# A change to a kernel

A Trainium2 kernel in raw Bass. Each change is traced through the code before it is run; then its result is given, and at the end why.

## The inputs

From the reference program:

~~~python
D_MODEL = 1024
BATCH = 1
SEQ = 256
DEPTH = 2
GRID_W = 64
CTX_LEN = 256
CHUNK = 128
A_GROUPS = 4
A_W = D_MODEL // 2
A_GROUP_DIM = A_W // A_GROUPS
B_HEAD_DIM = 64
B_W = D_MODEL // 2
B_HEADS = B_W // B_HEAD_DIM
WIN_H = 8
WIN_W = 16
MIX_IN = 2 * A_W + 3 * B_W
MIX_OUT = A_W + B_W
CONV_K = 31
CONV_W = D_MODEL
FFN = 4 * D_MODEL
N_EVEN = (DEPTH + 1) // 2
N_ODD = DEPTH // 2
EPS = 1e-6
NEG = -1e30
DEPTH_2 = 1
HEAD_DIM = 64
MOBA_HEADS = 8
DSA_HEADS = 8
N_HEADS = MOBA_HEADS + DSA_HEADS
MIX_WIDTH = N_HEADS * HEAD_DIM
MOBA_WIDTH = MOBA_HEADS * HEAD_DIM
DSA_WIDTH = DSA_HEADS * HEAD_DIM
MOBA_BLOCK = 256
MOBA_TOPK = 3
IDX_HEADS = 4
IDX_DIM = 64
DSA_TOPK_MAX = 256
N_BUCKETS = 32
MAX_DISTANCE = 4096
PEER_HEADS = 8
PEER_NKEYS = 128
PEER_EXPERTS = PEER_NKEYS * PEER_NKEYS
PEER_DKEY = 256
PEER_TOPK = 16
Q_CHUNK = 128
T_CHUNK = 128
PROJ_WIDTH = 3 * MOBA_WIDTH + 3 * DSA_WIDTH + IDX_HEADS * IDX_DIM + IDX_DIM + IDX_HEADS
_drawn_inputs = setup_inputs
def setup_inputs(seed=0):
    out = dict(first_inputs(seed))
    for name, value in second_inputs(seed + 1).items():
        if name != "x":
            out[name + "_2"] = value
    return out
def setup_inputs(seed=0):
    import zlib
    import numpy as np
    out = dict(_drawn_inputs(seed))
    spreads = {}
    factors = {'ln_v_g': 5.24,
     'b_sp': 2.967,
     'rpb': 8.0,
     'b_pw1': 8.0,
     'b_dw': 6.36,
     'ln_c_g': 4.646,
     'ln_c_b': 8.0,
     'b_pw2': 7.309,
     'b_ada_2': 3.113,
     'norm_attn_2': 6.692,
     'norm_ffn_2': 6.301,
     'norm_final_2': 2.798}
    for name, (base, spread) in spreads.items():
        noise = np.random.default_rng([zlib.crc32(name.encode()), seed]).standard_normal(out[name].shape)
        drawn = base * np.exp(spread * noise) if base else spread * noise
        out[name] = __import__('jax').numpy.asarray(drawn.astype(out[name].dtype))
    for name, factor in factors.items():
        out[name] = (out[name] * factor).astype(out[name].dtype)
    return out
~~~

## The kernel

This version passes the check below. Parts that the changes do not touch are left out, as marked.

~~~python
from contextlib import ExitStack
import concourse.bass as bass
from concourse import mybir
F32 = mybir.dt.float32
F32R = mybir.dt.float32r
U32 = mybir.dt.uint32
ALU = mybir.AluOpType
ACT = mybir.ActivationFunctionType
AX = mybir.AxisListType
NEG = -1e30
GONE = -3e38
EPS = 1e-6
SLOTS = 3
SPLITS = 3
COLS = [("c", 8), ("cc", 8), ("c2", 8), ("bm0", 48), ("bm1", 48), ("bm2", 48), ("ng", 32), ("lng", 4),
        ("bpw1", 16), ("wdw", 248), ("bdw", 8), ("lcg", 8), ("lcb", 8), ("bpw2", 8), ("na", 8), ("nf", 8), ("fg", 8)]
class Engine:
    def __init__(self, name, eng, sem):
        self.name, self.eng, self.sem, self.n, self.seen = name, eng, sem, 0, {}
    def wait(self, *marks):
        for m in marks:
            if m is None:
                continue
            if isinstance(m, list):
                self.wait(*m)
                continue
            key, sem, v = m
            if self.seen.get(key, 0) < v:
                self.eng.wait_ge(sem, v)
                self.seen[key] = v
    def did(self, ins):
        self.n += 1
        ins.then_inc(self.sem, 1)
        return (self.name, self.sem, self.n)
class Place:
    def __init__(self, ap, name=None, sem=None):
        self.ap, self.name, self.sem, self.n, self.free, self.here = ap, name, sem, 0, [], None
class Rota:
    def __init__(self, places):
        self.places, self.at = places, -1
    def next(self):
        self.at = (self.at + 1) % len(self.places)
        return self.places[self.at]
def program(nc, A, out):
    ctx = ExitStack()
    with ctx:
        def sb(name, shape, dt=F32):
            return ctx.enter_context(nc.sbuf_tensor(name, shape, dt))
        def sem(name):
            return ctx.enter_context(nc.semaphore(name))
        PE = Engine("pe", nc.tensor, sem("s_pe"))
        V = Engine("v", nc.vector, sem("s_v"))
        S = Engine("s", nc.scalar, sem("s_s"))
        G = Engine("g", nc.gpsimd, sem("s_g"))
        SP = Engine("sp", nc.sync, None)
        te, ve, se, ge = nc.tensor, nc.vector, nc.scalar, nc.gpsimd
# ... lines 57 to 59 left out
        HID = sb("HID", [128, 7168])
# ... lines 61 to 73 left out
        M = sb("M", [128, 4, 48])
# ... lines 75 to 80 left out
        def esb(name, shape, dt=F32):
            return early.enter_context(nc.sbuf_tensor(name, shape, dt))
        hH, hL = esb("hH", [128, 8, 256], F32R), esb("hL", [128, 8, 256], F32R)
        XB = esb("XB", [128, 4096], F32R)
        XH = XB[:, 0:2048].rearrange("p (k t) -> p k t", k=8)
        XL = XB[:, 2048:4096].rearrange("p (k t) -> p k t", k=8)
        WB = esb("WB", [128, SPLITS, 2, 1024], F32R)
        ring = esb("ring", [128, SLOTS, 4096])
        def f(ap):
            return ap.bitcast(F32)
        col, at = {}, 0
# ... lines 92 to 94 left out
        banks = [ctx.enter_context(nc.psum_tensor(f"ps{i}", [128, 512], F32)) for i in range(8)]
# ... lines 96 to 98 left out
        def bank():
            return (psum4 if use4[0] else psum6).next()
        OB = B8[6:]
        slots = Rota([Place(ring[:, i, :], f"slot{i}", sem(f"s_slot{i}")) for i in range(SLOTS)])
        n_once = [0]
        def once(dst, src, eng=SP, *marks):
            n_once[0] += 1
            s = sem(f"s_once{n_once[0]}")
            eng.wait(*marks)
            eng.eng.dma_start(dst, src).then_inc(s, 16)
            return (f"once{n_once[0]}", s, 16)
        def load(src):
            p = slots.next()
            SP.wait(*p.free)
            p.n += 16
            nc.sync.dma_start(p.ap, src).then_inc(p.sem, 16)
            p.here = (p.name, p.sem, p.n)
            p.free = []
            return p
# ... lines 118 to 144 left out
        plan = [(name, i, kind, u) for name, i, kind in plan for u in range(4)]
        splits = Rota([Place(WB[:, i, :, :]) for i in range(SPLITS)])
        ready, slot, pool_helps = [], [None], [True]
        def split_next():
            name, i, kind, u = plan.pop(0)
            if u == 0:
                slot[0] = load(A[name][i])
            w = slot[0]
            p = splits.next()
            if kind == "toks":
                src, shape = w.ap[:, 1024 * u:1024 * u + 1024], lambda x: x
            elif kind == "rows":
                src, shape = w.ap.rearrange("p (k c) -> p k c", k=8)[:, :, 128 * u:128 * u + 128], \
                    lambda x: x.rearrange("p (k c) -> p k c", k=8)
            else:
                src, shape = w.ap.rearrange("p (k c) -> p k c", k=4)[:, :, 256 * u:256 * u + 256], \
                    lambda x: x.rearrange("p (k c) -> p k c", k=4)
            hi, lo = p.ap[:, 0, :], p.ap[:, 1, :]
            S.wait(w.here, *p.free)
            t = S.did(se.activation(shape(hi), src, ACT.Copy))
            E = G if u == 3 and pool_helps[0] else V
            E.wait(w.here, t, *p.free)
            t = E.did(E.eng.tensor_tensor(shape(lo), src, f(shape(hi)), ALU.subtract))
            w.free.append(t)
            ready.append((name, u, hi, lo, t, p))
        def take(name):
            while len(ready) < SPLITS and plan:
                split_next()
            got = ready.pop(0)
            assert got[0] == name
            PE.wait(got[4])
            return got[2], got[3], got[5]
        for b in range(4):
            w = load(A["wm0"][b])
            p = bank()
            PE.wait(m_sc[0], m_sc[1], w.here, *p.free)
            for m in range(4):
                for kt in range(8):
                    mm = te.matmul(p.ap[:, 2 * m:2 * m + 2], w.ap[:, kt * 512 + m * 128:kt * 512 + m * 128 + 128],
                                   sc3[:, 0:2, kt], start=(kt == 0), stop=(kt == 7))
            t = PE.did(mm)
            w.free = [t]
            V.wait(t, m_cols)
            pv = p.ap[:, 0:8].rearrange("p (m c) -> p c m", c=2)
            t1 = V.did(ve.tensor_tensor(M[:, 0, 4 * b:4 * b + 4], pv[:, 0, :], col["bm0"][:, 4 * b:4 * b + 4], ALU.add))
            t2 = V.did(ve.tensor_tensor(M[:, 3, 4 * b:4 * b + 4], pv[:, 1, :], col["bm0"][:, 4 * b:4 * b + 4], ALU.add))
            p.free = [t1, t2]
            m_M0 = t2
        m_M = {}
        acc_free = [None, None]
        def mod_units():
            na = 0
            for layer, src, sci, cgs in ((0, "um0", 0, range(2, 6)), (1, "um1", 0, range(6)), (2, "um2", 2, range(6))):
                for ci, cg in enumerate(cgs):
                    a, na = na % 2, na + 1
                    for kp in range(2):
                        w = load(A[src][ci * 2 + kp])
                        V.wait(w.here, m_sc[sci])
                        for k4 in range(4):
                            kt = 4 * kp + k4
                            wk = w.ap[:, k4 * 1024:k4 * 1024 + 1024]
                            if kt == 0:
                                V.wait(acc_free[a])
                                t = V.did(ve.tensor_scalar(acc[:, a, :], wk, sc3[:, sci, 0:1], None, ALU.mult))
                            else:
                                V.wait(t)
                                t = V.did(ve.scalar_tensor_tensor(out=acc[:, a, :], in0=wk, scalar=sc3[:, sci, kt:kt + 1],
                                                                  in1=acc[:, a, :], op0=ALU.mult, op1=ALU.add))
                        w.free = [t]
                        if kp == 0:
                            yield
                    p = bank()
                    PE.wait(t, m_ones, *p.free)
                    for j in range(8):
                        mm = te.matmul(p.ap[:, j:j + 1], acc[:, a, j * 128:j * 128 + 128], ones[:, 0:1], start=True, stop=True)
                    t = PE.did(mm)
                    acc_free[a] = t
                    V.wait(t)
                    t = V.did(ve.tensor_tensor(M[:, layer, 8 * cg:8 * cg + 8], p.ap[:, 0:8],
                                               col[f"bm{layer}"][:, 8 * cg:8 * cg + 8], ALU.add))
                    p.free = [t]
                    m_M[(layer, cg)] = t
                    if layer == 2 and cg == 5:
                        for half in range(2):
                            c = slice(half * 512, half * 512 + 512)
                            p = bank()
                            PE.wait(m_ones, *p.free)
                            t = PE.did(te.matmul(p.ap[:, :], ones[:], acc[:, a, c], start=True, stop=True))
                            V.wait(t, m_g2b)
                            t = V.did(ve.tensor_tensor(g2row[:, c], p.ap[:, :], g2row[:, c], ALU.add))
                            p.free = [t]
                            m_g2row.append(t)
                    yield
        m_g2b = once(g2row[:], A["g2b"].partition_broadcast(128), S)
        m_g2row = []
        units = mod_units()
        def mods(n=1):
            for _ in range(n):
                next(units, None)
        nb = [0]
        def rstd(p, scale=1.0):
            i = nb[0] % 2
            nb[0] += 1
            r = rr[:, i, :]
            t = V.did(ve.tensor_scalar(r, p.ap[:, 0:256], scale, EPS, ALU.mult, ALU.add))
            p.free = [t]
            S.wait(t)
            t = S.did(se.activation(r, r, ACT.Sqrt))
            V.wait(t)
            t = V.did(ve.reciprocal(r, r))
            return r, t
        sq_free = []
        def moments(src, marks):
            p = bank()
            S.wait(sq_free)
            for kt in range(8):
                S.wait(marks[kt])
                t = S.did(se.activation(sq[:, kt, :], src[:, kt, :], ACT.Square))
                PE.wait(t, m_onesn, *(p.free if kt == 0 else []))
                mm = te.matmul(p.ap[:, 0:256], onesn[:], sq[:, kt, :], start=(kt == 0), stop=(kt == 7))
            V.wait(PE.did(mm))
            return p
        def norm(src, marks, a, m_a, b, m_b, hi, lo):
            r, t = rstd(moments(src, marks))
            V.wait(t, m_a)
            out_marks = []
            for kt in range(8):
                t = V.did(ve.scalar_tensor_tensor(out=sq[:, kt, :], in0=src[:, kt, :], scalar=a[:, kt:kt + 1],
                                                  in1=r, op0=ALU.mult, op1=ALU.mult))
                S.wait(t, m_b)
                t1 = S.did(se.activation(hi[:, kt, :], sq[:, kt, :], ACT.Identity, bias=b[:, kt:kt + 1]))
                V.wait(t1, t)
                out_marks.append(V.did(ve.scalar_tensor_tensor(out=lo[:, kt, :], in0=sq[:, kt, :], scalar=b[:, kt:kt + 1],
                                                               in1=f(hi[:, kt, :]), op0=ALU.add, op1=ALU.subtract)))
            sq_free[:] = [t1, out_marks[-1]]
            return out_marks
        def norm_plain(src, marks, a, dst):
            r, t = rstd(moments(src, marks))
            V.wait(t)
            return [V.did(ve.scalar_tensor_tensor(out=dst[:, kt, :], in0=src[:, kt, :], scalar=a[:, kt:kt + 1],
                                                  in1=r, op0=ALU.mult, op1=ALU.mult)) for kt in range(8)]
        na = [0]
        def affine(layer, half, g, mark):
            i = na[0] % 6
            na[0] += 1
            V.wait(mark)
            t = V.did(ve.scalar_tensor_tensor(out=ab[:, i, :], in0=M[:, layer, 24 * half + 8:24 * half + 16], scalar=1.0,
                                              in1=g, op0=ALU.add, op1=ALU.mult))
            return ab[:, i, :], t, M[:, layer, 24 * half:24 * half + 8]
        def rows_of(name, outs, tiles=4):
            for m in range(tiles):
                wh, wl, place = take(name)
                for hi, lo, marks, use in outs:
                    p = bank()
                    PE.wait(*p.free)
                    for kt in range(8):
                        PE.wait(marks[kt])
                        c = slice(kt * 128, kt * 128 + 128)
                        te.matmul(p.ap[:, 0:256], wh[:, c], hi[:, kt, :], start=(kt == 0), stop=False)
                        te.matmul(p.ap[:, 0:256], wh[:, c], lo[:, kt, :], start=False, stop=False)
                        mm = te.matmul(p.ap[:, 0:256], wl[:, c], hi[:, kt, :], start=False, stop=(kt == 7))
                    t = PE.did(mm)
                    place.free = [t]
                    p.free = [use(m, p.ap[:, 0:256], t)]
        def toks_of(name, outs):
            bk = [(o, j, bank()) for o in outs for j in range(2)]
            for u in range(4):
                wh, wl, place = take(name)
                for (hi, lo, marks, use), j, p in bk:
                    PE.wait(*(p.free if u == 0 else []))
                    for i in range(2):
                        kt = 2 * u + i
                        PE.wait(marks[kt])
                        c, r = slice(i * 512, i * 512 + 512), slice(j * 128, j * 128 + 128)
                        te.matmul(p.ap[:, :], hi[:, kt, r], wh[:, c], start=(kt == 0), stop=False)
                        te.matmul(p.ap[:, :], hi[:, kt, r], wl[:, c], start=False, stop=False)
                        mm = te.matmul(p.ap[:, :], lo[:, kt, r], wh[:, c], start=False, stop=(kt == 7))
                    t = PE.did(mm)
                    place.free = [t]
                    if u == 3:
                        p.free = [use(j, p.ap[:, :], t)]
        turn = [0]
        def copy(dst, src, t, scale=None):
            turn[0] += 1
            if turn[0] % 2:
                S.wait(t)
                return S.did(se.activation(dst, src, ACT.Copy))
            V.wait(t)
            return V.did(ve.tensor_copy(dst, src))
# ... lines 334 to 342 left out
        gsq = HID[:, 6144:6656]
        gm = HID[:, 6656:7168]
        gel = cT.rearrange("p k t -> p (k t)")[:, 0:1024].rearrange("p (j c) -> p j c", j=2)
        t_gel = [None, None]
        def use(j, ps, t):
            S.wait(t)
            t_gel[j] = S.did(se.activation(gel[:, j, :], ps, ACT.Gelu_apprx_tanh))
            return t_gel[j]
        toks_of("w_in", [(hH, hL, h_m, use)])
        mods()
        t_u = []
        def use(m, ps, t):
            S.wait(t)
            t_u.append(S.did(se.activation(uT[:, m, :], ps, ACT.Gelu_apprx_tanh)))
            return t_u[-1]
        rows_of("w_in", [(hH, hL, h_m, use)])
        mods()
        t_gn = []
        for j in range(2):
            gv = gel[:, j, :].rearrange("p (g c) -> p g c", g=4)
# ... lines 363 to 366 left out
            V.wait(V.did(ve.tensor_scalar(mu, mu, 1.0 / 128, None, ALU.mult)))
            V.wait(V.did(ve.tensor_tensor(gv, gv, mu.unsqueeze(2).broadcast_to([128, 4, 128]), ALU.subtract)))
            V.wait(V.did(ve.tensor_tensor(sv, gv, gv, ALU.mult)))
            V.wait(V.did(ve.tensor_reduce(var, sv, AX.X, ALU.add)))
# ... lines 371 to 378 left out
        def use(m, ps, t):
            t_q.append(copy(qT[:, m, :], ps, t))
            return t_q[-1]
        rows_of("w_in", [(hH, hL, h_m, use)])
        mods()
        t_k = []
        def keep(dst, marks, c=slice(0, 256)):
            def use(m, ps, t):
                marks.append(copy(dst[:, m, c], ps, t))
                return marks[-1]
            return use
        rows_of("w_in", [(hH, hL, h_m, keep(kT, t_k)), (XH, XL, hc_m, keep(kT, t_k, slice(256, 512)))])
        mods()
        t_v = []
        toks_of("w_in", [(hH, hL, h_m, keep(vN[:, 0:2, :], t_v, slice(0, 512))),
                         (XH, XL, hc_m, keep(vN[:, 2:4, :], t_v, slice(0, 512)))])
        mods()
        def to_cat(base, n, src, t):
            c = slice(n * 128, n * 128 + 128)
            s3 = src.rearrange("p (g c) -> p g c", g=4)
            S.wait(t)
            t = S.did(se.activation(XH[:, base:base + 4, c], s3, ACT.Copy))
            V.wait(t)
            t = V.did(ve.tensor_tensor(XL[:, base:base + 4, c], s3, f(XH[:, base:base + 4, c]), ALU.subtract))
            V.wait(t)
            return t
        t_cat = []
        for n in range(2):
# ... lines 407 to 417 left out
            p.free = [t1]
            V.wait(t1)
            t = V.did(ve.tensor_tensor(gm.rearrange("p (g c) -> p g c", g=4), gsq.rearrange("p (g c) -> p g c", g=4),
                                       uT[:, :, n * 128:n * 128 + 128], ALU.mult))
            t = to_cat(0, n, gm, t)
        t_cat.append(t)
        def attend(units, keys, q_of, k_of, v_of, score, base, marks):
            st, done = {}, []
            PE.wait(m_id, marks)
            def head(i):
# ... lines 428 to 433 left out
                prev = st.get(i - 2)
                V.wait(t, prev and prev["t_tr"])
                S.wait(t, prev and prev["t_tr"])
                ts = score(n, h, p.ap, Pb)
                p.free = list(ts)
# ... lines 439 to 444 left out
            def turned(i):
# ... lines 446 to 453 left out
                eng = V if i % 2 else S
                eng.wait(t, st[i - 2]["t_o"] if i >= 2 else None)
                if i % 2:
                    t = V.did(ve.tensor_copy(PT2[:, i % 2, 0:nk], p.ap[:, 0:nk]))
# ... lines 458 to 461 left out
            def summed(i):
                n, h = units[i]
                nj = keys(n) // 128
                o = OB[n]
                PE.wait(st[i]["t_pt"], *(o.free if h == 0 else []))
                for j in range(nj):
                    mm = te.matmul(o.ap[:, h * 64:h * 64 + 64], PT2[:, i % 2, j * 128:j * 128 + 128], v_of(h, j),
# ... lines 469 to 471 left out
                if h == 7:
                    V.wait(t, st[i]["t_p"], done)
                    t1 = V.did(ve.reciprocal(sums[:, 8 * n:8 * n + 8], sums[:, 8 * n:8 * n + 8]))
                    V.wait(t1)
                    t1 = V.did(ve.tensor_tensor(On[:].rearrange("p (h d) -> p h d", h=8), o.ap.rearrange("p (h d) -> p h d", h=8),
                                                sums[:, 8 * n:8 * n + 8].unsqueeze(2).broadcast_to([128, 8, 64]), ALU.mult))
                    o.free = [t1]
                    p = bank()
                    PE.wait(t1, *p.free)
                    for j in range(4):
                        mm = te.transpose(p.ap[:, j * 128:j * 128 + 128], On[:, j * 128:j * 128 + 128], ident[:])
# ... lines 483 to 495 left out
        def score(n, h, ps, Pb):
            t2 = S.did(se.activation(Pb[:, 256:512], ps[:, 256:512], ACT.Copy, scale=0.125))
            V.wait(t2)
            t1 = V.did(ve.scalar_tensor_tensor(out=Pb[:, 0:256], in0=ps[:, 0:256], scalar=0.125, in1=bv[:, h, n, :],
                                               op0=ALU.mult, op1=ALU.add))
            return [t1, t2]
# ... lines 502 to 508 left out
        def residual(kt0, gate, m_g):
            def use(m, ps, t):
                kt = kt0 + m
                V.wait(t, m_g, x_m[kt])
                x_m[kt] = V.did(ve.scalar_tensor_tensor(out=xT[:, kt, :], in0=ps, scalar=gate[:, kt:kt + 1],
                                                        in1=xT[:, kt, :], op0=ALU.mult, op1=ALU.add))
                return x_m[kt]
            return use
        for b in range(2):
            rows_of("w_out", [(XH, XL, [t_cat] * 8, residual(4 * b, M[:, 0, 16:24], m_M[(0, 2)]))])
            mods()
        mods()
        relu = HID[:, 0:2048].rearrange("p (b m t) -> p b m t", b=2, m=4)
        def mlp(layer, g, w1, w2):
            a, t_a, b = affine(layer, 1, g, [m_M[(layer, 3)], m_M[(layer, 4)]])
            h_m = norm(xT, x_m, a, t_a, b, m_M[(layer, 3)], hH, hL)
            use4[0] = True
            t_h = {}
            last = residual(0, M[:, layer, 40:48], None)
            down_done = {}
            def down(s):
                hi = XB[:, 2048 * (s % 2):2048 * (s % 2) + 1024].rearrange("p (m t) -> p m t", m=4)
                lo = XB[:, 2048 * (s % 2) + 1024:2048 * (s % 2) + 2048].rearrange("p (m t) -> p m t", m=4)
                for u in range(4):
                    wh, wl, place = take(w2)
                    o = B8[4 + u]
                    for i in range(2):
                        out_ = o.ap[:, 256 * i:256 * i + 256]
                        if s == 0 and i == 0:
                            PE.wait(*o.free)
                        for k in range(4):
                            PE.wait(t_h[(s, k)])
                            c = slice(k * 256 + i * 128, k * 256 + i * 128 + 128)
                            te.matmul(out_, wh[:, c], hi[:, k, :], start=(s == 0 and i == 0 and k == 0), stop=False,
                                      skip_group_check=True)
                            te.matmul(out_, wh[:, c], lo[:, k, :], start=False, stop=False, skip_group_check=True)
                            mm = te.matmul(out_, wl[:, c], hi[:, k, :], start=False, stop=(s == 7 and k == 3),
                                           skip_group_check=True)
                    t = PE.did(mm)
                    place.free = [t]
                    down_done[s] = t
                    if s == 7:
                        V.wait(m_M[(layer, 5)])
                        for i in range(2):
                            o.free = [last(2 * u + i, o.ap[:, 256 * i:256 * i + 256], t)]
            for s in range(8):
                hi = XB[:, 2048 * (s % 2):2048 * (s % 2) + 1024].rearrange("p (m t) -> p m t", m=4)
                lo = XB[:, 2048 * (s % 2) + 1024:2048 * (s % 2) + 2048].rearrange("p (m t) -> p m t", m=4)
                def use(m, ps, t):
                    r = relu[:, s % 2, m, :]
                    S.wait(t, down_done.get(s - 2), t_h.get((s - 2, m)))
                    t_ps = S.did(se.activation(r, ps, ACT.Relu))
                    G.wait(t_ps)
                    t = G.did(ge.tensor_tensor(r, r, r, ALU.mult))
                    S.wait(t)
                    t = S.did(se.activation(hi[:, m, :], r, ACT.Copy))
                    V.wait(t)
                    t_h[(s, m)] = V.did(ve.tensor_tensor(lo[:, m, :], r, f(hi[:, m, :]), ALU.subtract))
                    return t_ps
                rows_of(w1, [(hH, hL, h_m, use)])
                mods()
                if s:
                    down(s - 1)
                if s % 2:
                    mods()
            down(7)
            use4[0] = False
        mlp(0, col["ng"][:, 8:16], "ff1_0", "ff2_0")
        m_bias2 = once(bias[:], A["bias2"], SP, ("v", V.sem, t_attn1))
        a, t_a, b = affine(1, 0, col["ng"][:, 16:24], [m_M[(1, 1)]])
        h_m = norm(xT, x_m, a, t_a, b, m_M[(1, 0)], hH, hL)
        yp = HID[:, 0:8 * 288].rearrange("p (k t) -> p k t", k=8)
# ... lines 581 to 584 left out
        t_pad = [V.did(ve.memset(yp[:, :, 0:15], 0.0)), V.did(ve.memset(yp[:, :, 271:286], 0.0))]
        V.wait(m_M[(1, 2)])
        t_gb = V.did(ve.tensor_tensor(ab[:, 4, :], M[:, 1, 16:24], col["bpw2"], ALU.mult))
        y_m = [None] * 8
        g_m = [None] * 8
        wdw = col["wdw"].rearrange("p (k c) -> p k c", k=31)
        pool_helps[0] = False
        ON_V, ON_POOL, ON_PE = (0, 1, 2, 4, 5), (3,), (6, 7)
        def conv_v():
            for kt in ON_V:
                V.wait(g_m[kt])
                t = V.did(ve.tensor_scalar(yc[:, kt, :], yp[:, kt, 0:256], wdw[:, 0, kt:kt + 1], col["bdw"][:, kt:kt + 1],
                                           ALU.mult, ALU.add))
                yield kt
                for k in range(1, 31):
                    V.wait(t)
                    t = V.did(ve.scalar_tensor_tensor(out=yc[:, kt, :], in0=yp[:, kt, k:k + 256], scalar=wdw[:, k, kt:kt + 1],
                                                      in1=yc[:, kt, :], op0=ALU.mult, op1=ALU.add))
                    if k == 30:
                        y_m[kt] = t
                    yield kt
        taps = conv_v()
        v_at = [0]
        def pump(n):
            for _ in range(n):
                if v_at[0] < 31 * len(ON_V) and g_m[ON_V[v_at[0] // 31]] is not None:
                    next(taps)
                    v_at[0] += 1
        def conv_pool(kt):
            G.wait(g_m[kt])
            G.wait(G.did(ge.tensor_scalar(yc[:, kt, :], yp[:, kt, 0:256], wdw[:, 0, kt:kt + 1], col["bdw"][:, kt:kt + 1],
                                          ALU.mult, ALU.add)))
            for k in range(1, 31):
                G.wait(G.did(ge.tensor_scalar(ctmp, yp[:, kt, k:k + 256], wdw[:, k, kt:kt + 1], None, ALU.mult)))
                t = G.did(ge.tensor_tensor(yc[:, kt, :], yc[:, kt, :], ctmp, ALU.add))
                G.wait(t)
            y_m[kt] = t
        taken = [0]
        def use(m, ps, t):
            i = taken[0]
            taken[0] += 1
            kt = i // 2
            if i % 2 == 0:
                S.wait(t, g_m[kt - 4] if kt >= 4 else None)
                g_m[kt] = None
                sig[kt] = S.did(se.activation(sg[:, kt % 4, :], ps, ACT.Sigmoid, bias=col["bpw1"][:, 8 + kt:9 + kt]))
                pump(8)
                return sig[kt]
            V.wait(t, sig[kt], t_pad)
            t = V.did(ve.scalar_tensor_tensor(out=yp[:, kt, 15:271], in0=ps, scalar=col["bpw1"][:, kt:kt + 1],
                                              in1=sg[:, kt % 4, :], op0=ALU.add, op1=ALU.mult))
            g_m[kt] = t
            if kt in ON_POOL:
                conv_pool(kt)
            pump(8)
            return t
# ... lines 641 to 646 left out
        for kt in ON_PE:
# ... lines 648 to 660 left out
        pool_helps[0] = True
        p = bank()
        order = sorted(range(8), key=lambda k: (k in ON_PE, k in ON_V, k))
        for i, kt in enumerate(order):
            PE.wait(y_m[kt], *(p.free if i == 0 else []))
            mm = te.matmul(p.ap[:, 0:256], onesn[:], yc[:, kt, :], start=(i == 0), stop=(i == 7))
        V.wait(PE.did(mm), y_m)
        for kt in range(8):
            y_m[kt] = V.did(ve.tensor_tensor(yc[:, kt, :], yc[:, kt, :], p.ap[:, 0:256], ALU.subtract))
        p.free = [y_m[7]]
        r, t = rstd(moments(yc, y_m))
        V.wait(t, y_m)
        for kt in range(8):
            y_m[kt] = V.did(ve.scalar_tensor_tensor(out=yc[:, kt, :], in0=yc[:, kt, :], scalar=col["lcg"][:, kt:kt + 1], in1=r,
                                                    op0=ALU.mult, op1=ALU.mult))
        for kt in range(8):
# ... lines 677 to 684 left out
            def use(m, ps, t):
                kt = 4 * b + m
                S.wait(t, t_gb)
                t = S.did(se.activation(tmp[:, kt, :], ps, ACT.Identity, bias=ab[:, 4, kt:kt + 1], scale=M[:, 1, 16 + kt:17 + kt]))
                V.wait(t, x_m[kt])
                x_m[kt] = V.did(ve.tensor_tensor(xT[:, kt, :], xT[:, kt, :], tmp[:, kt, :], ALU.add))
                return t
            rows_of("pw2", [(XH, XL, y_m, use)])
        mlp(1, col["ng"][:, 24:32], "ff1_1", "ff2_1")
        mods(40)
        x_m = norm_plain(xT, x_m, col["fg"], xT)
        a, t_a, b = affine(2, 0, col["na"], [m_M[(2, 1)]])
        h_m = norm(xT, x_m, a, t_a, b, m_M[(2, 0)], hH, hL)
        parts = [HID[:, 1024 * i:1024 * i + 1024] for i in range(6)]
# ... lines 699 to 710 left out
        def use(m, ps, t):
            if m < 2:
                t_iq.append(copy(iq[:, m, :], ps, t))
                return t_iq[-1]
            S.wait(t)
            t1 = S.did(se.activation(sq[:, 0, :], ps, ACT.Square))
            t2 = S.did(se.activation(ik, ps, ACT.Copy))
            t_iq.append(t2)
            q = bank()
            PE.wait(t1, *q.free)
            V.wait(PE.did(te.matmul(q.ap[:, 0:256], onesn[:], sq[:, 0, :], start=True, stop=True)))
            r, t = rstd(q, 8.0)
            V.wait(t, t2)
            t_iq.append(V.did(ve.tensor_tensor(ik, ik, r, ALU.mult)))
            return t2
# ... lines 726 to 769 left out
        for dst, marks, kind in ((mq, t_m, rows_of), (mk, t_m, rows_of), (mv, t_m, toks_of),
                                 (dq, t_d, rows_of), (dk, t_d, rows_of), (dv, t_d, toks_of)):
# ... lines 772 to 774 left out
        def score(n, h, ps, Pb):
            nk = 128 * (n + 1)
            return [V.did(ve.scalar_tensor_tensor(out=Pb, in0=ps[:, 0:nk], scalar=0.125, in1=b2[:, h, 256 - nk:256],
                                                  op0=ALU.mult, op1=ALU.add))]
# ... lines 779 to 784 left out
        def score(n, h, ps, Pb):
            nk = 128 * (n + 1)
            V.wait(V.did(ve.scalar_tensor_tensor(out=Pb, in0=ps[:, 0:nk], scalar=0.125, in1=b2[:, 8 + h, 256 - nk:256],
                                                 op0=ALU.mult, op1=ALU.add)))
            return [V.did(ve.tensor_tensor(Pb, Pb, pen[:, n, 0:nk], ALU.add))]
# ... lines 790 to 805 left out
            def use(m, ps, t):
                t_pq.append(copy(pq[:, 4 * s + m, :], ps, t))
                return t_pq[-1]
# ... lines 809 to 878 left out
        def scores(n):
# ... lines 880 to 891 left out
            return ts
        def best16(vals, idx, src, work):
            V.wait(V.did(ve.max(vals[:, 0:8], src)))
            V.did(ve.max_index(idx[:, 0:8], vals[:, 0:8], src))
            V.wait(V.did(ve.match_replace(work, vals[:, 0:8], src, GONE)))
            V.wait(V.did(ve.max(vals[:, 8:16], work)))
            t = V.did(ve.max_index(idx[:, 8:16], vals[:, 8:16], work))
            V.wait(t)
            return t
# ... lines 901 to 931 left out
        LOT = 2
        def gather(n, h, k0):
            got = []
            G.wait(t_eu[(n, h)])
            for k in range(k0, k0 + LOT):
                r = rows.next()
                G.wait(*r.free)
                r.n += 16
                nc.gpsimd.indirect_dma_start(r.ap, None, A["uv"], bass.IndirectOffsetOnAxis(ap=eu[:, h, k:k + 1], axis=0))\
                    .then_inc(r.sem, 16)
                r.here = (r.name, r.sem, r.n)
                got.append(r)
            return got
        def dot(n, h, k0, got):
            V.wait(t_nat)
            for i, r in enumerate(got):
                V.wait(r.here)
                t = V.did(ve.tensor_tensor_reduce(r.ap[:, 0:1024], r.ap[:, 0:1024], hN[:, n, :], 1.0, 0.0, ALU.mult, ALU.add,
                                                  dots[:, h, k0 + i:k0 + i + 1]))
            t_gath[h] = t
            S.wait(t)
            t = S.did(se.activation(dots[:, h, k0:k0 + LOT], dots[:, h, k0:k0 + LOT], ACT.Gelu))
            return t
# ... lines 955 to 994 left out
        def behind():
            n, h, k0, got, t = pending.pop(0)
            t = mix(n, h, k0, got, t)
            if h == 7 and k0 == 16 - LOT:
                fin.append(finish(n, t))
        queue = []
# ... lines 1001 to 1019 left out
def kernel(**inputs):
# ... lines 1021 to 1023 left out
    x = {k: np.asarray(v) for k, v in inputs.items()}
    def column(v):
        return v.reshape(-1, 128).T
    def tiled(w, c=512):
        k, n = w.shape
        return np.ascontiguousarray(w.reshape(k // 128, 128, n // c, c).transpose(2, 1, 0, 3).reshape(n // c, 128, k // 128 * c))
    def units(w):
        return np.ascontiguousarray(w.reshape(2, 4, 128, 6, 1024).transpose(3, 0, 2, 1, 4).reshape(12, 128, 4096))
    def channels(v):
        return np.ascontiguousarray(v[0].T.reshape(8, 128, 256).transpose(1, 0, 2))
    arr = {}
    arr["cols"] = np.ascontiguousarray(np.concatenate([
# ... lines 1036 to 1040 left out
    arr["xT"] = channels(x["x"])
    arr["cxT"] = channels(x["ctx"])
    arr["wm0"] = tiled(x["w_mod"][0][:, 0:2048])
    arr["um0"] = units(x["w_mod"][0])[4:]
    arr["um1"] = units(x["w_mod"][1])
    arr["um2"] = units(x["w_ada_2"][0])
    arr["g2b"] = np.ascontiguousarray(x["b_ada_2"][0, 5120:6144])
    arr["w_in"] = tiled(x["w_in"][0])
    arr["wspT"] = np.ascontiguousarray(x["w_sp"][0].transpose(2, 0, 1).reshape(128, 512))
    arr["bsp"] = np.ascontiguousarray(x["b_sp"][0].reshape(512))
    arr["w_out"] = tiled(x["w_out"][0])
    for i in range(2):
        arr[f"ff1_{i}"] = tiled(x["w_ff1"][i])
        arr[f"ff2_{i}"] = np.ascontiguousarray(x["w_ff2"][i].reshape(8, 4, 128, 1024).transpose(0, 2, 1, 3).reshape(8, 128, 4096))
    w = x["w_pw1"][0].reshape(1024, 2, 8, 128)[:, ::-1]
    arr["pw1"] = tiled(w.transpose(0, 2, 1, 3).reshape(1024, 2048))
    arr["pw2"] = tiled(x["w_pw2"][0])
    w = x["w_in_2"][0]
    arr["w_in2"] = tiled(np.concatenate([w[:, 0:3328], w[:, 3328:3392], w[:, 3328:3392], w[:, 3392:3396],
                                         np.zeros((1024, 124), w.dtype)], axis=1))
    arr["w_out2"] = tiled(x["w_out_2"][0])
    arr["wq"] = tiled(x["peer_wq_2"][0])
    arr["subT"] = np.ascontiguousarray(x["peer_subkeys_2"][0].reshape(16, 128, 128).transpose(2, 0, 1).reshape(128, 2048))
    arr["uv"] = np.concatenate([x["peer_u_2"][0], x["peer_v_2"][0]], axis=1)
# ... lines 1065 to 1069 left out
    lo = np.clip(qc - 8, 0, 48)
# ... lines 1071 to 1079 left out
    aps = {k: nc.dram_tensor(f"in_{k}", v.shape, mybir.dt.from_np(v.dtype), kind="ExternalInput").ap() for k, v in arr.items()}
    out = nc.dram_tensor("out_0", (1, 256, 1024), F32, kind="ExternalOutput").ap()
# ... lines 1082 to 1085 left out
~~~

## The check

Each version is built for the chip and then run in the instruction-level simulator with its race detector on. The run must end, and the outputs must be finite and agree with the reference within bounds. A version can fail by a data race, a semaphore race, a deadlock, NaN or inf, wrong values, a read of memory that it has not written, or a refusal by the build. The simulator fills memory that was never written with NaN and refuses most reads of bytes that still belong to an earlier tile.

## Change 1, to the kernel above

~~~diff
--- before.py
+++ after.py
@@ -10,7 +10,7 @@
 NEG = -1e30
 GONE = -3e38
 EPS = 1e-6
-SLOTS = 3
+SLOTS = 6
 SPLITS = 3
 COLS = [("c", 8), ("cc", 8), ("c2", 8), ("bm0", 48), ("bm1", 48), ("bm2", 48), ("ng", 32), ("lng", 4),
         ("bpw1", 16), ("wdw", 248), ("bdw", 8), ("lcg", 8), ("lcb", 8), ("bpw2", 8), ("na", 8), ("nf", 8), ("fg", 8)]
@@ -85,7 +85,7 @@
         XH = XB[:, 0:2048].rearrange("p (k t) -> p k t", k=8)
         XL = XB[:, 2048:4096].rearrange("p (k t) -> p k t", k=8)
         WB = esb("WB", [128, SPLITS, 2, 1024], F32R)
-        ring = esb("ring", [128, SLOTS, 4096])
+        ring = esb("ring", [128, SLOTS, 2048])
         def f(ap):
             return ap.bitcast(F32)
         col, at = {}, 0
@@ -110,6 +110,7 @@
         def load(src):
             p = slots.next()
             SP.wait(*p.free)
+            assert p.n == 0 or p.free
             p.n += 16
             nc.sync.dma_start(p.ap, src).then_inc(p.sem, 16)
             p.here = (p.name, p.sem, p.n)
@@ -145,24 +146,26 @@
         plan = [(name, i, kind, u) for name, i, kind in plan for u in range(4)]
         splits = Rota([Place(WB[:, i, :, :]) for i in range(SPLITS)])
         ready, slot, pool_helps = [], [None], [True]
+        rate = [0, 0]
         def split_next():
             name, i, kind, u = plan.pop(0)
-            if u == 0:
-                slot[0] = load(A[name][i])
+            if u % 2 == 0:
+                slot[0] = load(A[name][2 * i + u // 2])
             w = slot[0]
+            v = u % 2
             p = splits.next()
             if kind == "toks":
-                src, shape = w.ap[:, 1024 * u:1024 * u + 1024], lambda x: x
+                src, shape = w.ap[:, 1024 * v:1024 * v + 1024], lambda x: x
             elif kind == "rows":
-                src, shape = w.ap.rearrange("p (k c) -> p k c", k=8)[:, :, 128 * u:128 * u + 128], \
+                src, shape = w.ap.rearrange("p (k c) -> p k c", k=8)[:, :, 128 * v:128 * v + 128], \
                     lambda x: x.rearrange("p (k c) -> p k c", k=8)
             else:
-                src, shape = w.ap.rearrange("p (k c) -> p k c", k=4)[:, :, 256 * u:256 * u + 256], \
+                src, shape = w.ap.rearrange("p (k c) -> p k c", k=4)[:, :, 256 * v:256 * v + 256], \
                     lambda x: x.rearrange("p (k c) -> p k c", k=4)
             hi, lo = p.ap[:, 0, :], p.ap[:, 1, :]
             S.wait(w.here, *p.free)
             t = S.did(se.activation(shape(hi), src, ACT.Copy))
-            E = G if u == 3 and pool_helps[0] else V
+            E = G if pool_helps[0] and (u == 3 or (kind == "down" and u == 1)) else V
             E.wait(w.here, t, *p.free)
             t = E.did(E.eng.tensor_tensor(shape(lo), src, f(shape(hi)), ALU.subtract))
             w.free.append(t)
@@ -172,36 +175,41 @@
                 split_next()
             got = ready.pop(0)
             assert got[0] == name
+            rate[1] += rate[0]
+            while rate[1] >= 1:
+                rate[1] -= 1
+                mods()
             PE.wait(got[4])
             return got[2], got[3], got[5]
-        for b in range(4):
+        for b in range(8):
             w = load(A["wm0"][b])
             p = bank()
             PE.wait(m_sc[0], m_sc[1], w.here, *p.free)
-            for m in range(4):
+            for m in range(2):
                 for kt in range(8):
-                    mm = te.matmul(p.ap[:, 2 * m:2 * m + 2], w.ap[:, kt * 512 + m * 128:kt * 512 + m * 128 + 128],
+                    mm = te.matmul(p.ap[:, 2 * m:2 * m + 2], w.ap[:, kt * 256 + m * 128:kt * 256 + m * 128 + 128],
                                    sc3[:, 0:2, kt], start=(kt == 0), stop=(kt == 7))
             t = PE.did(mm)
             w.free = [t]
             V.wait(t, m_cols)
-            pv = p.ap[:, 0:8].rearrange("p (m c) -> p c m", c=2)
-            t1 = V.did(ve.tensor_tensor(M[:, 0, 4 * b:4 * b + 4], pv[:, 0, :], col["bm0"][:, 4 * b:4 * b + 4], ALU.add))
-            t2 = V.did(ve.tensor_tensor(M[:, 3, 4 * b:4 * b + 4], pv[:, 1, :], col["bm0"][:, 4 * b:4 * b + 4], ALU.add))
+            pv = p.ap[:, 0:4].rearrange("p (m c) -> p c m", c=2)
+            t1 = V.did(ve.tensor_tensor(M[:, 0, 2 * b:2 * b + 2], pv[:, 0, :], col["bm0"][:, 2 * b:2 * b + 2], ALU.add))
+            t2 = V.did(ve.tensor_tensor(M[:, 3, 2 * b:2 * b + 2], pv[:, 1, :], col["bm0"][:, 2 * b:2 * b + 2], ALU.add))
             p.free = [t1, t2]
             m_M0 = t2
         m_M = {}
         acc_free = [None, None]
+        half_read = [False]
         def mod_units():
             na = 0
             for layer, src, sci, cgs in ((0, "um0", 0, range(2, 6)), (1, "um1", 0, range(6)), (2, "um2", 2, range(6))):
                 for ci, cg in enumerate(cgs):
                     a, na = na % 2, na + 1
-                    for kp in range(2):
-                        w = load(A[src][ci * 2 + kp])
+                    for kp in range(4):
+                        w = load(A[src][ci * 4 + kp])
                         V.wait(w.here, m_sc[sci])
-                        for k4 in range(4):
-                            kt = 4 * kp + k4
+                        for k4 in range(2):
+                            kt = 2 * kp + k4
                             wk = w.ap[:, k4 * 1024:k4 * 1024 + 1024]
                             if kt == 0:
                                 V.wait(acc_free[a])
@@ -210,9 +218,11 @@
                                 V.wait(t)
                                 t = V.did(ve.scalar_tensor_tensor(out=acc[:, a, :], in0=wk, scalar=sc3[:, sci, kt:kt + 1],
                                                                   in1=acc[:, a, :], op0=ALU.mult, op1=ALU.add))
-                        w.free = [t]
-                        if kp == 0:
-                            yield
+                            half_read[0] = k4 == 0
+                            if k4 == 1:
+                                w.free = [t]
+                            if kt < 7:
+                                yield
                     p = bank()
                     PE.wait(t, m_ones, *p.free)
                     for j in range(8):
@@ -238,6 +248,10 @@
         m_g2b = once(g2row[:], A["g2b"].partition_broadcast(128), S)
         m_g2row = []
         units = mod_units()
+        def settle():
+            rate[0] = 0
+            if half_read[0]:
+                mods()
         def mods(n=1):
             for _ in range(n):
                 next(units, None)
@@ -343,20 +357,19 @@
         gsq = HID[:, 6144:6656]
         gm = HID[:, 6656:7168]
         gel = cT.rearrange("p k t -> p (k t)")[:, 0:1024].rearrange("p (j c) -> p j c", j=2)
+        rate[0] = 2
         t_gel = [None, None]
         def use(j, ps, t):
             S.wait(t)
             t_gel[j] = S.did(se.activation(gel[:, j, :], ps, ACT.Gelu_apprx_tanh))
             return t_gel[j]
         toks_of("w_in", [(hH, hL, h_m, use)])
-        mods()
         t_u = []
         def use(m, ps, t):
             S.wait(t)
             t_u.append(S.did(se.activation(uT[:, m, :], ps, ACT.Gelu_apprx_tanh)))
             return t_u[-1]
         rows_of("w_in", [(hH, hL, h_m, use)])
-        mods()
         t_gn = []
         for j in range(2):
             gv = gel[:, j, :].rearrange("p (g c) -> p g c", g=4)
@@ -380,7 +393,6 @@
             t_q.append(copy(qT[:, m, :], ps, t))
             return t_q[-1]
         rows_of("w_in", [(hH, hL, h_m, use)])
-        mods()
         t_k = []
         def keep(dst, marks, c=slice(0, 256)):
             def use(m, ps, t):
@@ -388,11 +400,9 @@
                 return marks[-1]
             return use
         rows_of("w_in", [(hH, hL, h_m, keep(kT, t_k)), (XH, XL, hc_m, keep(kT, t_k, slice(256, 512)))])
-        mods()
         t_v = []
         toks_of("w_in", [(hH, hL, h_m, keep(vN[:, 0:2, :], t_v, slice(0, 512))),
                          (XH, XL, hc_m, keep(vN[:, 2:4, :], t_v, slice(0, 512)))])
-        mods()
         def to_cat(base, n, src, t):
             c = slice(n * 128, n * 128 + 128)
             s3 = src.rearrange("p (g c) -> p g c", g=4)
@@ -514,23 +524,34 @@
                                                         in1=xT[:, kt, :], op0=ALU.mult, op1=ALU.add))
                 return x_m[kt]
             return use
+        while (0, 2) not in m_M:
+            mods()
         for b in range(2):
             rows_of("w_out", [(XH, XL, [t_cat] * 8, residual(4 * b, M[:, 0, 16:24], m_M[(0, 2)]))])
-            mods()
-        mods()
         relu = HID[:, 0:2048].rearrange("p (b m t) -> p b m t", b=2, m=4)
         def mlp(layer, g, w1, w2):
             a, t_a, b = affine(layer, 1, g, [m_M[(layer, 3)], m_M[(layer, 4)]])
             h_m = norm(xT, x_m, a, t_a, b, m_M[(layer, 3)], hH, hL)
             use4[0] = True
+            rate[0] = 0.9
             t_h = {}
+            tails = []
             last = residual(0, M[:, layer, 40:48], None)
             down_done = {}
+            def tail():
+                if tails:
+                    s, m, hi, lo, r, t = tails.pop(0)
+                    S.wait(t)
+                    t = S.did(se.activation(hi[:, m, :], r, ACT.Copy))
+                    V.wait(t)
+                    t_h[(s, m)] = V.did(ve.tensor_tensor(lo[:, m, :], r, f(hi[:, m, :]), ALU.subtract))
             def down(s):
                 hi = XB[:, 2048 * (s % 2):2048 * (s % 2) + 1024].rearrange("p (m t) -> p m t", m=4)
                 lo = XB[:, 2048 * (s % 2) + 1024:2048 * (s % 2) + 2048].rearrange("p (m t) -> p m t", m=4)
                 for u in range(4):
                     wh, wl, place = take(w2)
+                    if u == 0:
+                        tail()
                     o = B8[4 + u]
                     for i in range(2):
                         out_ = o.ap[:, 256 * i:256 * i + 256]
@@ -560,19 +581,17 @@
                     t_ps = S.did(se.activation(r, ps, ACT.Relu))
                     G.wait(t_ps)
                     t = G.did(ge.tensor_tensor(r, r, r, ALU.mult))
-                    S.wait(t)
-                    t = S.did(se.activation(hi[:, m, :], r, ACT.Copy))
-                    V.wait(t)
-                    t_h[(s, m)] = V.did(ve.tensor_tensor(lo[:, m, :], r, f(hi[:, m, :]), ALU.subtract))
+                    tail()
+                    tails.append((s, m, hi, lo, r, t))
                     return t_ps
                 rows_of(w1, [(hH, hL, h_m, use)])
-                mods()
                 if s:
                     down(s - 1)
-                if s % 2:
-                    mods()
             down(7)
             use4[0] = False
+            settle()
+        while (0, 4) not in m_M:
+            mods()
         mlp(0, col["ng"][:, 8:16], "ff1_0", "ff2_0")
         m_bias2 = once(bias[:], A["bias2"], SP, ("v", V.sem, t_attn1))
         a, t_a, b = affine(1, 0, col["ng"][:, 16:24], [m_M[(1, 1)]])
@@ -589,6 +608,7 @@
         g_m = [None] * 8
         wdw = col["wdw"].rearrange("p (k c) -> p k c", k=31)
         pool_helps[0] = False
+        rate[0] = 0
         ON_V, ON_POOL, ON_PE = (0, 1, 2, 4, 5), (3,), (6, 7)
         def conv_v():
             for kt in ON_V:
@@ -690,8 +710,10 @@
                 x_m[kt] = V.did(ve.tensor_tensor(xT[:, kt, :], xT[:, kt, :], tmp[:, kt, :], ALU.add))
                 return t
             rows_of("pw2", [(XH, XL, y_m, use)])
+        while (1, 4) not in m_M:
+            mods()
         mlp(1, col["ng"][:, 24:32], "ff1_1", "ff2_1")
-        mods(40)
+        mods(400)
         x_m = norm_plain(xT, x_m, col["fg"], xT)
         a, t_a, b = affine(2, 0, col["na"], [m_M[(2, 1)]])
         h_m = norm(xT, x_m, a, t_a, b, m_M[(2, 0)], hH, hL)
@@ -1024,11 +1046,15 @@
     x = {k: np.asarray(v) for k, v in inputs.items()}
     def column(v):
         return v.reshape(-1, 128).T
-    def tiled(w, c=512):
+    def streamed(w):
+        n = w.shape[1] // 512
+        return np.ascontiguousarray(w.reshape(4, 2, 128, n, 512).transpose(3, 0, 2, 1, 4).reshape(4 * n, 128, 1024)
+                                    .reshape(n, 2, 2, 128, 1024).transpose(0, 1, 3, 2, 4).reshape(2 * n, 128, 2048))
+    def tiled(w, c=256):
         k, n = w.shape
         return np.ascontiguousarray(w.reshape(k // 128, 128, n // c, c).transpose(2, 1, 0, 3).reshape(n // c, 128, k // 128 * c))
     def units(w):
-        return np.ascontiguousarray(w.reshape(2, 4, 128, 6, 1024).transpose(3, 0, 2, 1, 4).reshape(12, 128, 4096))
+        return np.ascontiguousarray(w.reshape(4, 2, 128, 6, 1024).transpose(3, 0, 2, 1, 4).reshape(24, 128, 2048))
     def channels(v):
         return np.ascontiguousarray(v[0].T.reshape(8, 128, 256).transpose(1, 0, 2))
     arr = {}
@@ -1041,23 +1067,25 @@
     arr["xT"] = channels(x["x"])
     arr["cxT"] = channels(x["ctx"])
     arr["wm0"] = tiled(x["w_mod"][0][:, 0:2048])
-    arr["um0"] = units(x["w_mod"][0])[4:]
+    arr["um0"] = units(x["w_mod"][0])[8:]
     arr["um1"] = units(x["w_mod"][1])
     arr["um2"] = units(x["w_ada_2"][0])
     arr["g2b"] = np.ascontiguousarray(x["b_ada_2"][0, 5120:6144])
-    arr["w_in"] = tiled(x["w_in"][0])
+    def blocks(w, kinds):
+        return np.concatenate([(tiled if k == "r" else streamed)(w[:, 512 * i:512 * i + 512]) for i, k in enumerate(kinds)])
+    arr["w_in"] = blocks(x["w_in"][0], "rtrrt")
     arr["wspT"] = np.ascontiguousarray(x["w_sp"][0].transpose(2, 0, 1).reshape(128, 512))
     arr["bsp"] = np.ascontiguousarray(x["b_sp"][0].reshape(512))
     arr["w_out"] = tiled(x["w_out"][0])
     for i in range(2):
         arr[f"ff1_{i}"] = tiled(x["w_ff1"][i])
-        arr[f"ff2_{i}"] = np.ascontiguousarray(x["w_ff2"][i].reshape(8, 4, 128, 1024).transpose(0, 2, 1, 3).reshape(8, 128, 4096))
+        arr[f"ff2_{i}"] = np.ascontiguousarray(x["w_ff2"][i].reshape(8, 4, 128, 2, 512).transpose(0, 3, 2, 1, 4).reshape(16, 128, 2048))
     w = x["w_pw1"][0].reshape(1024, 2, 8, 128)[:, ::-1]
     arr["pw1"] = tiled(w.transpose(0, 2, 1, 3).reshape(1024, 2048))
     arr["pw2"] = tiled(x["w_pw2"][0])
     w = x["w_in_2"][0]
-    arr["w_in2"] = tiled(np.concatenate([w[:, 0:3328], w[:, 3328:3392], w[:, 3328:3392], w[:, 3392:3396],
-                                         np.zeros((1024, 124), w.dtype)], axis=1))
+    arr["w_in2"] = blocks(np.concatenate([w[:, 0:3328], w[:, 3328:3392], w[:, 3328:3392], w[:, 3392:3396],
+                                         np.zeros((1024, 124), w.dtype)], axis=1), "rrtrrtr")
     arr["w_out2"] = tiled(x["w_out_2"][0])
     arr["wq"] = tiled(x["peer_wq_2"][0])
     arr["subT"] = np.ascontiguousarray(x["peer_subkeys_2"][0].reshape(16, 128, 128).transpose(2, 0, 1).reshape(128, 2048))
~~~

### Trace

1. The hunks, in order.
- `SLOTS` 3 to 6; `ring` `[128, SLOTS, 2048]`; three more `s_slot` semaphores.
- `load`: an assert on `p.n` and `p.free`.
- `split_next`: a load at even `u`, index `2 * i + u // 2`, source offsets by `v`; Pool also takes `u == 1` of kind "down". `take`: calls `mods()` at `rate[0]` per take.
- `wm0`: 8 blocks of 2 tiles, PSUM columns 0:4, `M` columns `2 * b`.
- `mod_units`: 4 loads of 2 k-tiles, a yield per k-tile, `half_read`; `settle` is new.
- Explicit `mods()` calls removed; `rate[0] = 2`; three `while` loops on `m_M`; `mods(400)`.
- `mlp`: `tails`/`tail`, `rate[0] = 0.9`, `settle()`.
- Host: `tiled` c=256, `streamed`, `units`, `blocks`, `ff2`, `um0[8:]`.

2. Space and semaphores. The ring held 3 * 4096 * 4 = 49152 bytes per partition and now holds 6 * 2048 * 4 = 49152. Three semaphores are added.

3. Rows layout. `tiled` gives block b as `[p, k*256 + c]` for columns 256b + c. Tile `u` reads block 2i + u//2 at 128v, which is column 512i + 256(u//2) + 128v = 512i + 128u. This equals the old tile. It holds for `w_out`, `ff1`, `pw1`, `pw2`, `wq`.

4. Toks layout. `streamed` on a 512-wide block first makes `[u, p, (i, 512)]` with k-tile 2u + i, then pairs the u's to `[half, p, (v, 1024)]`. `src = w.ap[:, 1024 * v:...]` gives k-tiles 2u, 2u+1, as `kt = 2 * u + i` in `toks_of` needs. The strings: `w_in` has 2560 columns, 5 blocks, "rtrrt"; the toks users are the gate half and `vN`, blocks 1 and 4. `w_in2` has 3584 columns, 7 blocks, "rrtrrtr"; mv is 2 and dv is 5, by the printed `(mq, mk, mv, dq, dk, dv)` loop. The plan's own lines are left out, so the block order there is taken from the uses. The consumer of `w_out2` is left out too.

5. Down and mods layouts. `ff2` becomes `[s, half, p, k, 512]`; `256 * v` inside half u//2 is column 256u, with shape `[128, 4, 256]` matching `shape(lo)`. `units` gives `[cg, kp, p, k4, 1024]`, k-tile 2kp + k4, read as `ci * 4 + kp`; `[8:]` skips cg 0 and 1. `wm0`: 2048/256 = 8 blocks, `kt * 256 + m * 128` for m 0 and 1, `M` columns 0:2 to 14:16. All agree.

6. Can a half-read slot be overwritten? A split slot gets `w.free.append(t)` after its first half, so the assert would not catch it. Inside one take with rate 2, the loads are at most a few before `v == 1` is split, out of six slots. The bulk `mods` are the danger: `while (0, 2)`, `while (0, 4)`, `while (1, 4)`, `mods(400)`. After T takes, `len(ready)` was 3 before the pop, so T + 2 splits are done. Each bulk point has T a multiple of 4, so the last split is `u == 1` and the next one is `u == 2`, which loads anew. No slot is half split there.

7. Mod slots. Each unit is 8 steps: k-tiles 0 to 6 yield, and the eighth ends after the `M` write. An odd step leaves `w.free == []`. With rate 2 every take ends on an even step. With 0.9 the next step comes within two takes, hence under six loads. At the end of `mlp`, `settle()` sees `half_read[0]` and finishes the pair. During `pw1`/`pw2` with rate 0, nothing is left open. The `while` loops stop at a unit's end, where `half_read[0]` is False.

8. Do mods inside `toks_of` steal a held bank? `bk` takes 2 or 4 banks before the first take, and their `p.free` stays stale until `u == 3`. A mod's `bank()` on a six-bank rota can go round after two calls beside 4 held. In `toks_of` there are 4 takes * 2 = 8 steps, and one unit needs one bank per 8 steps. The last block, with `kT` and `vN`: 4 held + 1 = 5, at most six. The three-bank unit is (2, 5), not reached here. The names `psum4`/`psum6` are defined in left-out lines; four and six places are taken from their names and from `OB = B8[6:]`.

9. Mods inside `mlp`. `rows_of` calls `bank()` after `take`, and `use` closes it at once. In `down` the accumulators are `B8[4 + u]`, while `use4[0]` confines mods to the four-bank rota. So the `start=True` of a mod matmul cannot clear bits of an open `down` group: the Trainium skill's PSUM page makes the clearing per bank and quadrant, silent when wrong, and the banks differ. The mod result is read by V after `V.wait(t)`.

10. Are the marks there when looked up? Takes before `w_out`: 20, 40 steps, 5 units: (0,2) to (0,5), (1,0). `w_out` adds 8 takes, 16 steps: 56, giving (1,1), (1,2). The first `mlp` has 64 takes * 0.9 = 57.6, so 57 steps: 113, which is odd, and `settle` makes 114. (1,3) to (1,5) end at step 80. The total is 16 * 8 = 128; the remaining 14 steps run in the second `mlp`. `affine(1, 0, ...)`, `V.wait(m_M[(1, 2)])`, `V.wait(m_M[(layer, 5)])` all find their keys. `affine(2, ...)` follows `mods(400)`.

11. `tail` by hand. s=0: `use(0)` appends (0,0); `use(1)` pops it; after m=3 (0,3) is left. s=1: `use(0)` pops (0,3); after m=3 (1,3) is left; `down(0)` finds `t_h[(0, 0..3)]` and at `u == 0` pops (1,3). s=2: `use(0)` finds an empty list, and `down(1)` finds (1,3). s=7: (7,3) is popped in `down(6)`; `down(7)` finds all four. No KeyError, no entry left over.

12. Overwrites under `tail`. Writing `hi` of step s needs `down(s-2)` finished: S waited `down_done.get(s - 2)` in `use`, before the later S copy, and V waits that copy. The tail in `down(s-1)` writes the other parity of `XB`. `relu` at (s, m) waits `t_h.get((s - 2, m))`, set by then; that V mark follows the S copy. Pool's square waits `t_ps`, and the S copy waits Pool's mark stored in the tuple. PE waits `t_h[(s, k)]`.

13. Pool taking `u == 1`: its operands are SBUF only, with `E.wait(w.here, t, *p.free)`; its mark goes into `w.free` and into `ready`, so both SP and PE wait for it. The V mark of `u == 0` stays in the list too.

14. Removed waits and cycles. Removing `w.free = [t]` for the first k-tile loses nothing, since the second V mark counts past the first. Every wait names a mark already issued in program order, including those from mods inside `take` (`PE.wait(t, m_ones, *p.free)`), so no cycle forms. `acc_free[a]` still guards `acc`. Slot semaphores: `SP.wait(*p.free)` follows a consumer that waited the former full count, so two DMAs are never in flight on one.

15. Weighing. No step ended in a fault. The riskiest new access is a mod's matmul inside `toks_of` with four banks held; it closes by `rate[0] = 2` giving exactly 8 steps against one `p = bank()` per 8. Next is the half-split slot in bulk mods, closed by the T + 2 count. What remains is left-out code: plan order, the consumer of `w_out2`, and any further `load`. The forecast is that the version passes.

Verdict before the run: it passes the check (chance of passing: 87 in 100).

### Result

The version passed the check.

## Why change 1 passed

A near version failed with a data race:

~~~text
RaceCondition: Single-core race (core 0)
WRITE(ring) without proper synchronization with prior op READ(ring) which is DVE instruction #391, but this WRITE is only synchronized with DVE instructions through #390. The current op is SDMA packets on HWDGE queue of SP (qSPDynamicHW) engines 0,1,2,3,4,5,6,7,8,9,10,11,12,13,14,15 (#119 on engine 0).
[cut]
~~~

From that version to this one:

~~~diff
--- before.py
+++ after.py
@@ -111,4 +111,5 @@
             p = slots.next()
             SP.wait(*p.free)
+            assert p.n == 0 or p.free
             p.n += 16
             nc.sync.dma_start(p.ap, src).then_inc(p.sem, 16)
@@ -199,4 +200,5 @@
         m_M = {}
         acc_free = [None, None]
+        half_read = [False]
         def mod_units():
             na = 0
@@ -217,4 +219,5 @@
                                 t = V.did(ve.scalar_tensor_tensor(out=acc[:, a, :], in0=wk, scalar=sc3[:, sci, kt:kt + 1],
                                                                   in1=acc[:, a, :], op0=ALU.mult, op1=ALU.add))
+                            half_read[0] = k4 == 0
                             if k4 == 1:
                                 w.free = [t]
@@ -246,4 +249,8 @@
         m_g2row = []
         units = mod_units()
+        def settle():
+            rate[0] = 0
+            if half_read[0]:
+                mods()
         def mods(n=1):
             for _ in range(n):
@@ -583,5 +590,5 @@
             down(7)
             use4[0] = False
-            rate[0] = 0
+            settle()
         while (0, 4) not in m_M:
             mods()
~~~

The weakest place is a mod slot read only by its first k-tile. `load` sets `p.free = []`, and `mod_units` sets `w.free = [t]` only when `k4 == 1`, so after an odd step SP has nothing to wait for on that slot.

By the first `mlp`, 28 takes at rate 2 have made 56 steps. Its 64 takes at 0.9 add 57, giving 113, which is odd: k-tile 0 of the fifteenth unit has been read and k-tile 1 has not. The near version then sets only `rate[0] = 0`. The `pw1` loads run round the six slots and reach the open one with an empty `p.free`. Its message fits: the write of `ring` follows DVE instruction #391 but is ordered only through #390. The message does not name the code line, but the `settle()` call is the only difference that changes the emitted program, and with it the race is gone.

`settle()` sees `half_read[0]` and runs step 114, which sets `w.free`; the rate is already 0 by then, and `mods()` does not depend on it. During the 0.9 phase the next step comes within two takes, long before six loads. The new assert would stop a build that reused a slot with no mark; on the near version that is not run.

The deciding rule is in the code: SP waits only for marks in `p.free`. The race detector's message confirms it.

On a chip. No chip run of this version is shown, and a pass in the simulator leaves that open.

The trace in hindsight. The forecast was right. Step 7 decided it, with the count of 113 in step 10: the odd step leaves `w.free == []` and `settle()` closes the pair. Step 15 ranked the banks in `toks_of` first, while the near run broke at the open slot.

Step 8 is false in "The last block, with `kT` and `vN`": `kT` is filled by `rows_of`; the four held banks belong to `vN` alone. Step 14 is false in "Removing `w.free = [t]` for the first k-tile": the old line ran once after four k-tiles, and no per-k-tile mark was put in `w.free`.

Steps 4, 8 and 15 rested on left-out lines for the plan order, the bank rotas and `w_out2`; the pass settles these in the simulator only.

To carry over. When a ring slot's release mark is set only after its last partial read, and the reader is a generator advanced at a fractional rate, count the steps at each point where the rate drops to zero and check that no slot is left part-read before later loads come round to it.
